# A change to a kernel

A Trainium2 kernel in raw Bass. Each change is traced through the code before it is run; then its result is given, and at the end why.

## The inputs

From the reference program:

~~~python
D_MODEL = 1024
BATCH = 1
SEQ = 256
DEPTH = 1
D_MIX = D_MODEL
D_MLSTM = D_MIX // 2
D_DIFF = D_MIX - D_MLSTM
ML_HEADS = 4
ML_HD = D_MLSTM // ML_HEADS
CONV_W = 4
CHUNK = 128
DA_HEADS = 4
DA_VD = D_DIFF // DA_HEADS
DA_QD = DA_VD // 2
Q_BLOCK = 128
REL_BUCKETS = 32
REL_MAX_DIST = 128
N_GROUPS = 4
EXP_PER_GROUP = 8
N_EXPERTS = N_GROUPS * EXP_PER_GROUP
TOP_K_FINE = 2
D_FF_EXP = 512
EPS = 1e-6
SUBLN_EPS = 1e-5
IN_COLS = 3 * D_MLSTM + 3 * D_DIFF
DEPTH_2 = 2
PLE_DIM = 256
D_FF = 2816
ROPE_THETA = 10000.0
RET_THETA = 10000.0
N_NORMS = 7
A_HEADS = 4
A_DK = 128
A_DV = 128
A_CHUNK = 64
B_Q_HEADS = 8
B_KV_HEADS = 2
B_HEAD_DIM = 64
B_WINDOW = 128
B_BLOCK = 128
C_HEADS = 4
C_DK = 256
C_DV = 512
C_CHUNK = 128
N_EVEN = (DEPTH_2 + 1) // 2
N_ODD = DEPTH_2 // 2
A_KW = A_HEADS * A_DK
A_VW = A_HEADS * A_DV
B_QW = B_Q_HEADS * B_HEAD_DIM
B_KW = B_KV_HEADS * B_HEAD_DIM
EVEN_IN = 2 * A_KW + 2 * A_VW + B_QW + 2 * B_KW
EVEN_OUT = A_VW + B_QW
C_KW = C_HEADS * C_DK
def setup_inputs(seed=0):
    out = dict(first_inputs(seed))
    for name, value in second_inputs(seed + 1).items():
        if name != "x":
            out[name + "_2"] = value
    return out
def setup_inputs(seed=0):
    import zlib
    import numpy as np
    out = dict(_drawn_inputs(seed))
    spreads = {}
    factors = {'b_rg': 3.401,
     'b_re': 3.521,
     'hgrn_lb_2': 6.872,
     'conv_b': 5.058,
     'm_norm_g': 3.312,
     'm_skip': 12.664,
     'da_norm_g': 2.976,
     'norm2_g': 2.815}
    for name, (base, spread) in spreads.items():
        noise = np.random.default_rng([zlib.crc32(name.encode()), seed]).standard_normal(out[name].shape)
        drawn = base * np.exp(spread * noise) if base else spread * noise
        out[name] = __import__('jax').numpy.asarray(drawn.astype(out[name].dtype))
    for name, factor in factors.items():
        out[name] = (out[name] * factor).astype(out[name].dtype)
    return out
~~~

## The kernel

This version passes the check below. Parts that the changes do not touch are left out, as marked.

~~~python
from contextlib import ExitStack
import numpy as np
import concourse.bass as bass
from concourse import mybir
ALU = mybir.AluOpType
ACT = mybir.ActivationFunctionType
F32 = mybir.dt.float32
F32R = mybir.dt.float32r
I32 = mybir.dt.int32
AX = mybir.AxisListType.X
P = 128
T = 256
NT = T // P
D = 1024
# ... lines 15 to 17 left out
NH = 4
# ... lines 19 to 29 left out
COLS = {}
# ... lines 31 to 81 left out
def two_block_kernel(nc, a, out):
# ... lines 83 to 86 left out
    with ctx:
# ... lines 88 to 90 left out
        def sig(name):
            if name not in signals:
                signals[name] = ctx.enter_context(nc.semaphore(name))
            return signals[name]
# ... lines 95 to 100 left out
        ah, al = aa[:, :, 0, :], aa[:, :, 1, :]
        x = sb("x", [P, NT, D])
        arena_at = (nc.sbuf_base + 31) // 32 * 32
        arena = sb("arena", [P, 12288])
        scr = sb("scr", [P, 2048])
# ... lines 106 to 110 left out
        sm = sb("sm", [P, 176])
        nrounds_i = sb("nrounds_i", [1, 8], I32)
        acc = ctx.enter_context(nc.psum_tensor("acc", [P, 4, 512], F32))
        pw = ctx.enter_context(nc.psum_tensor("pw", [P, 4, 512], F32))
        def two(ap):
            return ap.rearrange("p (c t) -> p c t", c=2)
        def cst(name):
            c0, n = COLS[name]
# ... lines 119 to 121 left out
        ident = cst("ident")
        rd = ah[:, :, :].bitcast(F32)
# ... lines 124 to 135 left out
        dlog = [a_.rearrange("p (c j) -> p c j", c=2) for a_ in (scr[:, 0:768], arena[:, 8192:8960])]
        dmix, dmixT = scr[:, 768:1152], scr[:, 1152:1536]
# ... lines 138 to 165 left out
        vb = arena[:, 5376:5632].rearrange("p (t n) -> p t n", t=NT)
        qr, kr = arena[:, 5632:6656], arena[:, 6656:7168]
        kd, bsum, eb, ks = (arena[:, 7680 + 1024 * k:8704 + 1024 * k] for k in range(4))
        oh = bsum.rearrange("p (t h d) -> p t h d", t=NT, h=NH)
        swl = [scr[:, 384 * k:384 * (k + 1)] for k in range(2)]
        swt = [scr[:, 768 + 384 * k:768 + 384 * (k + 1)] for k in range(2)]
# ... lines 172 to 178 stand in the diff
        junk1 = arena[:, 8192:10240].rearrange("p (t d) -> p t d", t=NT)
        junk = arena[:, 4096:6144].rearrange("p (t d) -> p t d", t=NT)
        diag = arena[:, 6144:6400].rearrange("p (t n) -> p t n", t=NT)
        sg = arena[:, 0:2048].rearrange("p (t d) -> p t d", t=NT)
        pt = arena[:, 2048:2560].rearrange("p (t n) -> p t n", t=NT)
        pp = arena[:, 8192:10240].rearrange("p (t d) -> p t d", t=NT)
        def cols_unit(w, c0):
            return w[:, c0:c0 + 256].rearrange("(k p) n -> p k n", p=P)
# ... lines 187 to 190 left out
        PAIRS = E // 2
        PU = 2 * RING
        M_SLOT = [4, 5, 10, 11, 0, 6, 1, 7, 2, 8, 3, 9]
        UB, n = {}, 0
        for l in range(2):
            for name, count in (("ffn1", 33), ("mix_in", 11 if l == 0 else 24), ("mix_out", 4 if l == 0 else 8),
                                ("ffn2", 33), ("ple_proj", 1), ("ple_gate", 4)):
                UB[(l, name)] = n
# ... lines 199 to 202 left out
        def small_col(k):
            return vcol[:, P + k:P + k + 1]
        V_CW, V_CB, V_MG, V_SK, V_DA, V_LB, V_HG, V_RG = 0, 16, 20, 24, 28, 29, 37, 38
        class Waits:
            def __init__(self, eng):
                self.eng, self.seen = eng, {}
            def more(self, name, n=1):
                self.seen[name] = self.seen.get(name, 0) + n
                self.eng.wait_ge(sig(name), self.seen[name])
            def passed(self, name, n=1):
                self.seen[name] = self.seen.get(name, 0) + n
        @block.sync
        def _(sp):
# ... lines 216 to 233 left out
            def expert_unit(n, x, dst_slot=None, landed="m_landed"):
                if n < 8:
                    wt = (a["w_eg"], a["w_eu"])[n % 2]
# ... lines 237 to 314 left out
        def _(pool):
# ... lines 316 to 342 left out
            pool.dma_start(scratch_dram, brow[0:NH, :].unsqueeze(1).broadcast_to([NH, P, 384])).then_inc(sig("bias_stored"), 16)
# ... lines 344 to 354 left out
            for l in range(2):
# ... lines 356 to 359 left out
                else:
                    pos_dst = scr[:, 512:768].bitcast(I32)
# ... lines 362 to 364 left out
                    small(sinks, bass.AP(a["attn_sinks_2"].tensor, 0, [[0, P], [1, 8]]), "pos")
                else:
                    small(cB[:, 0:DECAYS.shape[1]], a["decays"], "pos")
                w.more("gain_free")
                gain(a["norm_g_2"], (l * 7 + 3) * D)
# ... lines 370 to 377 stand in the diff
                      a["p_2"][l].rearrange("b (t p) n -> p (b t) n", p=P), "p_loaded")
                w.more("gain_free")
                gain(a["norm_g_2"], (l * 7 + 6) * D)
        def diff_out(w, mm, pe, h):
            w.more("weights_ready")
            for t in range(3):
                last = pe.transpose(acc[:, 2, t * P:(t + 1) * P], dmix[:, t * P:(t + 1) * P], ident)
# ... lines 385 to 389 left out
            v0, v1 = vd[:, 0, h * P:(h + 1) * P], vd[:, 1, h * P:(h + 1) * P]
            mm(b[:, 0:P], dmixT[:, 0:P], v0)
            mm(b[:, P:T], dmixT[:, P:2 * P], v0, True, False)
            mm(b[:, P:T], dmixT[:, 2 * P:3 * P], v1, False, True).then_inc(sig("heads_ready"), 1)
        @block.tensor
        def _(pe):
            w = Waits(pe)
            def mm(out, lhs, rhs, start=True, stop=True):
                return pe.matmul(out, lhs, rhs, start=start, stop=stop, skip_group_check=True)
# ... lines 399 to 404 left out
            def features(ep, u, bank, lo=0, n=2, it=0, per=0, arriving=False):
                unit_ready(ep, u, it, per)
                s = u % RING
                for m in range(lo, lo + n):
                    for k in range(KC):
                        if arriving and m == lo and k != 1:
                            w.more("act_ready", 2 if k == 0 else 1)
                        c = k * 256 + m * P
                        last = mm3(pw[:, bank, (m - lo) * T:(m - lo + 1) * T], wh[:, s, c:c + P], wl[:, s, c:c + P],
                                   ah[:, k, :], al[:, k, :], k == 0, k == KC - 1)
                return last
# ... lines 416 to 426 left out
            def tokens(ep, u, bank, c0=0, n=256, at=0):
                unit_ready(ep, u)
                s = u % RING
                for t in range(NT):
                    for k in range(KC):
                        last = mm3(pw[:, bank, at + t * n:at + (t + 1) * n], ah[:, k, t * P:(t + 1) * P],
                                   al[:, k, t * P:(t + 1) * P], wh[:, s, k * 256 + c0:k * 256 + c0 + n],
                                   wl[:, s, k * 256 + c0:k * 256 + c0 + n], k == 0, k == KC - 1)
                return last
            def rows(ep, u, chunk, start, stop, it=0, per=0, final=False, dst=acc, tile="first_tile"):
                unit_ready(ep, u, it, per)
                s = u % RING
                order = [(kk, t) for kk in range(2) for t in range(NT)]
                for kk, t in sorted(order, key=lambda a_: a_[1]) if final else order:
                    for half in range(2):
                        c = kk * D + half * 512
                        last = mm3(dst[:, 2 * t + half, :], ah[:, chunk + kk, t * P:(t + 1) * P],
                                   al[:, chunk + kk, t * P:(t + 1) * P], wh[:, s, c:c + 512], wl[:, s, c:c + 512],
                                   start and kk == 0, stop and kk == 1)
                    if final and (kk, t) == (1, 0):
                        last.then_inc(sig(tile), 1)
                return last.then_inc(sig(f"{ep}_used"), 1)
            def last_rows(ep, units, ready, tile="first_tile"):
                for u, _ in units:
                    unit_ready(ep, u)
                for t in range(NT):
                    for i, (u, chunk) in enumerate(units):
                        if t == 0:
                            ready(i)
                        s = u % RING
                        for kk in range(2):
                            for half in range(2):
                                c = kk * D + half * 512
                                last = mm3(acc[:, 2 * t + half, :], ah[:, chunk + kk, t * P:(t + 1) * P],
                                           al[:, chunk + kk, t * P:(t + 1) * P], wh[:, s, c:c + 512], wl[:, s, c:c + 512],
                                           False, i == 1 and kk == 1)
                        if t == 1:
                            last.then_inc(sig(f"{ep}_used"), 1)
                    if t == 0:
                        last.then_inc(sig(tile), 1)
# ... lines 467 to 552 left out
            for h in range(NH):
# ... lines 554 to 558 left out
                b, wt = pw[:, 2 + h % 2, :], mw[h % 2]
# ... lines 560 to 643 left out
            def down(i):
                for j in range(2):
                    for e in range(2):
                        landed(8 + 2 * j + e, i)
                    for cc in range(2):
                        c = 2 * j + cc
                        for half in range(2):
                            for e in range(2):
                                n = 8 + 2 * j + e
                                slot = 2 * RING + n - 8 if isinstance(i, int) else M_SLOT[n]
                                wt = mring[:, slot, cc * D + half * 512:cc * D + (half + 1) * 512]
# ... lines 655 to 704 left out
            pairs = nr * PAIRS + PAIRS
# ... lines 706 to 708 left out
            pe.sem_inc(sig("b_used"), RING)
# ... lines 710 to 769 left out
            def even():
# ... lines 771 to 819 left out
                def pairs(h):
                    if h >= 2:
                        w.more("pairs_used")
                    b = pw[:, h % 2, :]
                    q = qs[:, h * T:(h + 1) * T]
                    for m in range(4):
                        for n in range(2 * (m // 2), 4):
                            if n <= m:
                                lhs = ks[:, h * T + m * 64:h * T + m * 64 + 64]
                            elif n == m + 1:
                                lhs = kd[:, h * T + m * 64:h * T + m * 64 + 64]
                            else:
                                v = {(0, 2): 0, (0, 3): 1, (1, 3): 2}[(m, n)]
                                lhs = eb[:, v * T + h * 64:v * T + h * 64 + 64]
                            c = n * 64 + (P if m >= 2 else 0)
                            last = mm(b[64 * (m % 2):64 * (m % 2) + 64, c:c + 64], lhs, q[:, n * 64:n * 64 + 64])
                    last.then_inc(sig("pairs_ready"), 1)
                pairs(0)
                pairs(1)
                w.more("act_ready", 2)
                for h in range(NH):
                    if h + 2 < NH:
                        pairs(h + 2)
# ... lines 843 to 845 left out
                    b, wt = pw[:, 2 + h % 2, :], swl[h % 2]
                    v0, v1 = ia[:, 0, h * P:(h + 1) * P], ia[:, 1, h * P:(h + 1) * P]
                    mm(b[:, 0:P], wt[:, 0:P], v0)
                    mm(b[:, P:T], wt[:, P:T], v0, True, False)
                    mm(b[:, P:T], wt[:, T:T + P], v1, False, True).then_inc(sig("heads_ready"), 1)
                w.passed("pairs_used", 2)
                w.more("heads_copied", 2)
                o0 = UB[(0, "mix_out")]
                rows("b", o0, 4, True, False)
                rows("b", o0 + 1, 6, False, False)
                turn_heads(oh, pw[:, 0:2, :])
                w.more("act_ready", 4)
                last_rows("b", ((o0 + 2, 0), (o0 + 3, 2)), lambda i: None)
# ... lines 859 to 912 stand in the diff
                    w.more("consts", 16)
                    even()
                else:
                    odd()
                ffn(l, 2, 2 * l + 1)
                ple(l)
        def num_copy(w, act, h):
            w.more("heads_ready")
            src = pw[:, 2 + h % 2, 0:258].rearrange("p (t d) -> p t d", t=NT)
            act.activation(sm[:, 32:40].rearrange("p (t h) -> p t h", t=NT)[:, :, h:h + 1], src[:, :, P:P + 1],
                           ACT.Copy).then_inc(sig("den_copied"), 1)
            act.wait_ge(sig("den_copied"), h + 1)
            act.activation(ob[:, :, h, :], src[:, :, 0:P], ACT.Copy).then_inc(sig("heads_copied"), 1)
        @block.scalar
        def _(act):
            w = Waits(act)
            def split(ep, u, it=0, per=0):
                act.wait_ge(sig(f"{ep}_landed{u % RING}"), 16 * ((per // RING) * it + (u // RING + 1)))
                act.activation(wh[:, u % RING, :], raw[:, u % RING, :], ACT.Copy).then_inc(sig(f"{ep}_hi"), 1)
            def used(ep, u, it=0, per=0):
                act.wait_ge(sig(f"{ep}_used"), per * it + (u + 1 + RING))
            def rms(scale=1.0, bias=0.0, src=None, n=2):
                w.more("meansq_ready")
                act.activation(sm[:, 12:12 + n], sm[:, 10:10 + n] if src is None else src, ACT.Sqrt,
                               scale=scale, bias=bias).then_inc(sig("rms_ready"), 1)
            def norm_in(col):
                rms()
                w.more("rstd_ready")
                act.activation(scr[:, D:2 * D], x[:, 1, :], ACT.Copy, scale=sm[:, 15:16]).then_inc(sig("xn_ready"), 1)
                highs(col, KC)
            def highs(col, n, chunk=0):
                for c in range(n):
# ... lines 945 to 947 left out
                    act.activation(ah[:, chunk + c, :], src, ACT.Copy, scale=1.0 if col is None else col(c)).then_inc(sig("high"), 1)
# ... lines 949 to 953 left out
            act.activation(sm[:, 12:13], sm[:, 10:11], ACT.Sqrt).then_inc(sig("rms_ready"), 1)
            act.wait_ge(sig("x1_loaded"), 16)
            act.activation(junk1[:, 1, :], x[:, 1, :], ACT.Square, accum_out=sm[:, 11:12]).then_inc(sig("act_step"), 1)
            w.more("act_step")
            act.activation(sm[:, 13:14], sm[:, 11:12], ACT.Sqrt, scale=1.0 / D, bias=sm[:, 168:169]).then_inc(sig("rms_ready"), 1)
            split("a", 0)
            w.more("gains_turned")
            act.activation(vcol[:, 0:P], acc[:, 2, 0:P], ACT.Copy).then_inc(sig("vcol"), 1)
            w.more("vcol")
            highs(lambda c: vcol[:, 112 + c:113 + c], KC)
            def evac_in(u):
                used("a", u)
                src = pw[:, u % 4, :]
                if u in (4, 5):
                    act.activation(pF[:, u * 512:(u + 1) * 512], src, ACT.Sigmoid).then_inc(sig("proj_evac"), 1)
# ... lines 969 to 1020 left out
            for h in range(NH):
                w.more("exponents_ready", 2)
                for c in range(2):
                    k = 96 + 4 * (h % 2) + c
                    lo = dlog[h % 2]
                    act.activation(lo[:, c, 0:P], lo[:, c, 0:P], ACT.Exp, bias=sm[:, k:k + 1],
                                   accum_out=sm[:, k + 8:k + 9]).then_inc(sig("exponentials"), 1)
                    act.activation(lo[:, c, P:P + T], lo[:, c, P:P + T], ACT.Exp, bias=sm[:, k + 2:k + 3],
                                   accum_out=sm[:, k + 10:k + 11]).then_inc(sig("exponentials"), 1)
# ... lines 1030 to 1036 left out
            for h in range(NH):
                act.activation(ah[:, 4 + h, :], pw[:, h // 2, (h % 2) * T:(h % 2 + 1) * T], ACT.Copy,
                               scale=sm[:, 93:94]).then_inc(sig("high"), 1)
# ... lines 1040 to 1078 left out
            def eps_col(factor):
                return sm[:, 169:170] if factor == 4.0 else sm[:, 168:169]
            def sum_root(t, factor=1.0):
                w.more("sum_ready")
                act.activation(sm[:, 12 + t:13 + t], sm[:, 10 + t:11 + t], ACT.Sqrt, scale=factor / D,
                               bias=eps_col(factor)).then_inc(sig("rms_ready"), 1)
            def square_x(t):
                for half in range(2):
                    w.more("x_new")
                    part = slice(half * 512, (half + 1) * 512)
                    act.activation(junk[:, t, part], x[:, t, part], ACT.Square,
                                   accum_out=sm[:, 152 + 2 * t + half:153 + 2 * t + half]).then_inc(sig("squares"), 1)
# ... lines 1091 to 1132 left out
            def residual_rms(u, factor, normed=True):
                sqrt_table()
                for t in range(NT):
# ... lines 1136 to 1139 left out
                    for half in range(2):
                        if half == 1:
                            w.more("gained")
                        act.activation(junk[:, t, half * 512:(half + 1) * 512], acc[:, 2 * t + half, :], ACT.Square,
                                       accum_out=sm[:, 152 + 2 * t + half:153 + 2 * t + half]).then_inc(sig("squares"), 1)
# ... lines 1145 to 1147 left out
            def gated_rms(u, normed):
                for t in range(NT):
# ... lines 1150 to 1157 left out
                    for half in range(2):
                        w.more("ple_y")
                        act.activation(junk[:, t, half * 512:(half + 1) * 512], sg[:, t, half * 512:(half + 1) * 512], ACT.Square,
                                       accum_out=sm[:, 152 + 2 * t + half:153 + 2 * t + half]).then_inc(sig("squares"), 1)
# ... lines 1162 to 1169 left out
            def ple(l):
                w.passed("x_new", 4)
                v0 = UB[(l, "ple_proj")]
# ... lines 1173 to 1182 left out
            def even():
# ... lines 1184 to 1188 left out
                def evac(j):
                    used("b", u0 + j)
                    src = pw[:, j % 4, :]
                    tt = src.rearrange("p (t n) -> p t n", t=NT)
                    if j in (4, 5):
                        ins = act.activation(ia[:, :, (j - 4) * 256:(j - 3) * 256], tt, ACT.Copy)
                    elif j == 10:
                        act.activation(kb, src[:, 0:T], ACT.Copy).then_inc(sig("kb"), 1)
                        w.more("kb")
                        ins = act.activation(vb, src[:, T:2 * T].rearrange("p (t n) -> p t n", t=NT), ACT.Copy)
                    else:
                        c0 = j * 512 if j < 4 else (j - 2) * 512
                        func = {0: ACT.Silu, 1: ACT.Sigmoid, 3: ACT.Silu, 4: ACT.Copy}[j // 2]
                        ins = act.activation(arena[:, c0:c0 + 512], src, func)
                    ins.then_inc(sig("proj_evac"), 1)
                for j in range(3, 11):
                    split("b", u0 + j)
                    evac(j - 3)
                    if j == 7:
                        w.more("dve_result")
                        act.activation(kd, fk, ACT.Ln).then_inc(sig("act_result"), 1)
                    if j == 8:
                        w.more("dve_result")
                        b16 = bsum.rearrange("p (g c) -> p g c", c=64)
                        act.activation(eb, bsum, ACT.Exp).then_inc(sig("act_result"), 1)
                        act.activation(ks, bsum, ACT.Exp, scale=-1.0).then_inc(sig("act_result"), 1)
                        act.activation(sm[:, 136:152].unsqueeze(2), b16[:, :, 63:64], ACT.Exp).then_inc(sig("act_result"), 1)
                        w.more("dve_result")
                        act.activation(kd, kd, ACT.Exp).then_inc(sig("act_result"), 1)
                for j in range(8, 11):
                    evac(j)
                for j in range(4):
                    split("b", UB[(0, "mix_out")] + j)
                for h in range(8):
                    k = 96 + 8 * (h % 2)
                    w.more("exponents_ready")
                    for t, (c0, n) in enumerate(((0, P), (P, T))):
                        e = swl[h % 2][:, c0:c0 + n]
                        act.activation(e, e, ACT.Exp, bias=sm[:, k + t:k + t + 1], accum_out=sm[:, k + 2 + t:k + 3 + t]).then_inc(sig("exponentials"), 1)
                    act.activation(sm[:, k + 4:k + 6], sm[:, k:k + 2], ACT.Exp, bias=sinks[:, h:h + 1]).then_inc(sig("exponentials"), 1)
                    if h >= 1:
                        w.more("weights_turned_psum")
                        act.activation(swt[(h - 1) % 2], acc[:, (h - 1) % 2, 0:384], ACT.Copy).then_inc(sig("weights_turned"), 1)
                w.more("weights_turned_psum")
                act.activation(swt[1], acc[:, 1, 0:384], ACT.Copy).then_inc(sig("weights_turned"), 1)
                w.more("sw_out", 2)
                for b in range(2):
                    act.activation(ah[:, 4 + 2 * b:6 + 2 * b, :], two(pw[:, 2 + b, :]), ACT.Copy).then_inc(sig("high"), 1)
                for h in range(NH):
                    w.more("heads_ready")
                    act.activation(oh[:, :, h, :], pw[:, 2 + h % 2, 0:T].rearrange("p (t d) -> p t d", t=NT), ACT.Copy).then_inc(sig("heads_copied"), 1)
                w.more("dve_result")
                act.activation(sm[:, 72:80], sm[:, 64:72], ACT.Sqrt).then_inc(sig("act_result"), 1)
                for h in range(NH):
                    w.more("head_gated")
                    act.activation(ah[:, h, :], ga[:, h * T:(h + 1) * T], ACT.Copy).then_inc(sig("high"), 1)
                ahead(UB[(0, "ffn2")], 2)
                residual_rms(UB[(0, "mix_out")] + 3, 1.0)
            def odd():
                u0 = UB[(1, "mix_in")]
                norm_in(lambda c: norm_col(1, 2, c))
# ... lines 1250 to 1282 stand in the diff
                residual_rms(o0 + 7, 1.0)
            for l in range(2):
                ffn(l, 1, 2 * l)
                (even, odd)[l]()
                ffn(l, 2, 2 * l + 1)
                ple(l)
        @block.vector
        def _(dve):
            w = Waits(dve)
            def then(ins, name="dve_step", n=1):
                ins.then_inc(sig(name), 1)
                w.more(name, n)
            def split(ep, u, it=0, per=0):
                dve.wait_ge(sig(f"{ep}_hi"), per * it + (u + 1))
                dve.tensor_tensor(wl[:, u % RING, :], raw[:, u % RING, :], wh[:, u % RING, :].bitcast(F32),
                                  ALU.subtract).then_inc(sig(f"{ep}_lo"), 1)
            def mean_square(eps=EPS):
                for t in range(NT):
                    dve.tensor_tensor_reduce(scr[:, t * D:(t + 1) * D], x[:, t, :], x[:, t, :], 1.0 / D, eps,
                                             ALU.mult, ALU.add, sm[:, 10 + t:11 + t]).then_inc(sig("dve_step"), 1)
                w.more("dve_step", 2)
                dve.sem_inc(sig("meansq_ready"), 1)
            def norm_in(col):
                mean_square()
                w.more("rms_ready")
                then(dve.reciprocal(sm[:, 14:16], sm[:, 12:14]))
                dve.sem_inc(sig("rstd_ready"), 1)
                dve.tensor_scalar(scr[:, 0:D], x[:, 0, :], sm[:, 14:15], None, ALU.mult).then_inc(sig("xn_ready"), 1)
                w.passed("xn_ready", 2)
                lows(col, KC)
            def lows(col, n, chunk=0):
                for c in range(n):
# ... lines 1315 to 1317 left out
                    hi = rd[:, chunk + c, :]
                    if col is None:
                        ins = dve.tensor_tensor(al[:, chunk + c, :], src, hi, ALU.subtract)
                    else:
                        ins = dve.scalar_tensor_tensor(al[:, chunk + c, :], src, col(c), hi, ALU.mult, ALU.subtract)
                    ins.then_inc(sig("act_ready"), 1)
# ... lines 1324 to 1331 left out
            for t in range(NT):
                w.more("rms_ready")
                then(dve.reciprocal(sm[:, 14 + t:15 + t], sm[:, 12 + t:13 + t]))
                dve.tensor_scalar(scr[:, t * D:(t + 1) * D], x[:, t, :], sm[:, 14 + t:15 + t], None, ALU.mult).then_inc(sig("xn_ready"), 1)
# ... lines 1336 to 1342 left out
            def convolution():
                w.more("proj_evac", 2)
                w.more("vcol")
                for s in range(4):
                    for c in range(4):
                        src, dst = pF[:, F_C + c * T:F_C + (c + 1) * T], cact[:, c * T:(c + 1) * T]
                        tap = small_col(V_CW + (3 - s) * 4 + c)
                        if s == 0:
                            ins = dve.tensor_scalar(dst, src, tap, small_col(V_CB + c), ALU.mult, ALU.add)
                        else:
                            ins = dve.scalar_tensor_tensor(dst[:, s:T], src[:, 0:T - s], tap, dst[:, s:T], ALU.mult, ALU.add)
# ... lines 1354 to 1370 left out
                dve.tensor_scalar(g_i, acc[0:NH, 0, 0:T], gbias[0:NH, 0:1], None, ALU.add).then_inc(sig("dve_step"), 1)
# ... lines 1372 to 1406 left out
                dve.tensor_scalar(e[:, 0:T], mrow, sm[:, 16 + h:17 + h], 0.0, ALU.subtract, ALU.max).then_inc(sig("dve_step"), 1)
# ... lines 1408 to 1420 left out
                dve.scalar_tensor_tensor(mw[h % 2], pw[:, h % 2, 0:384], P ** -0.5, e, ALU.mult, ALU.mult).then_inc(sig("dve_step"), 1)
# ... lines 1422 to 1451 left out
                dve.tensor_tensor(src, src, bc(sm[:, 80:88]), ALU.mult).then_inc(sig("heads_normed"), 1)
# ... lines 1453 to 1461 left out
                dve.tensor_tensor(al[:, h, :], arena[:, F_C + h * T:F_C + (h + 1) * T], rd[:, h, :], ALU.subtract).then_inc(sig("act_ready"), 1)
            w.more("btile", 16)
            def diff_soft(h):
# ... lines 1465 to 1468 left out
                for t, (c0, n) in enumerate(((0, P), (P, T))):
                    bias = btile[:, h, T - n:T].unsqueeze(1).broadcast_to([P, 2, n])
                    dve.scalar_tensor_tensor(lo[:, :, c0:c0 + n], b[:, :, c0:c0 + n], 64 ** -0.5, bias, ALU.mult, ALU.add).then_inc(sig("dve_step"), 1)
# ... lines 1472 to 1486 left out
                    dve.tensor_scalar(lo[:, 1, c0:c0 + n], lo[:, 1, c0:c0 + n], sm[:, 113 + 2 * t:114 + 2 * t], None, ALU.mult).then_inc(sig("dve_step"), 1)
# ... lines 1488 to 1529 left out
                dve.tensor_tensor(lr[:, t, :], acc[:, 0, t * 36:(t + 1) * 36], br, ALU.add).then_inc(sig("dve_step"), 1)
# ... lines 1531 to 1582 left out
                dve.scalar_tensor_tensor(pos_all[:, t, 0:32], masks[:, t, :], -BIG, acc[:, 1, t * 32:(t + 1) * 32], ALU.mult, ALU.add).then_inc(sig("dve_step"), 1)
# ... lines 1584 to 1591 left out
                dve.tensor_scalar(pos_all[:, :, r * 32:(r + 1) * 32], pos_all[:, :, 0:32], -float(r * CAP), None, ALU.add).then_inc(sig("dve_step"), 1)
                dve.tensor_copy(gate_all[:, :, r * 32:(r + 1) * 32], gate_all[:, :, 0:32]).then_inc(sig("dve_step"), 1)
                dve.tensor_scalar(rt[:, 256 + r:257 + r], rt[:, 256:257], r * CAP + 0.5, None, ALU.is_gt).then_inc(sig("dve_step"), 1)
# ... lines 1595 to 1674 left out
                    dve.tensor_tensor(scr[:, t * D:t * D + 512], acc[:, 2 * t, :], gb[:, 0:512], ALU.mult).then_inc(sig("dve_step"), 1)
# ... lines 1676 to 1699 left out
                        dve.tensor_tensor(scr[:, t * D + h * 512:t * D + (h + 1) * 512], sg[:, t, part], gb[:, part], ALU.mult).then_inc(sig("dve_step"), 1)
# ... lines 1701 to 1750 left out
            def ple(l):
                v0 = UB[(l, "ple_proj")]
# ... lines 1753 to 1781 left out
            def even():
# ... lines 1783 to 1791 left out
                    dve.tensor_scalar(fk, fk, -1.0, 1.0, ALU.mult, ALU.add).then_inc(sig("dve_step"), 1)
# ... lines 1793 to 1800 left out
                def decayed():
                    w.more("act_result", 4)
                    dve.tensor_tensor(qs, qs, eb, ALU.mult).then_inc(sig("dve_step"), 1)
                    dve.tensor_tensor(ks, ks, fk, ALU.mult).then_inc(sig("dve_step"), 1)
                    dve.tensor_tensor(kd, kd, fk, ALU.mult).then_inc(sig("dve_step"), 1)
                    w.more("dve_step", 3)
                    dec = sm[:, 136:152].rearrange("p (h n) -> p h n", n=4)
                    kd4 = kd.rearrange("p (h n c) -> p h n c", n=4, c=64)
                    far = [eb[:, v * T:(v + 1) * T].rearrange("p (h c) -> p h c", h=NH) for v in range(3)]
                    def by(n):
                        return dec[:, :, n:n + 1].broadcast_to([P, NH, 64])
                    dve.tensor_tensor(far[2], kd4[:, :, 1, :], by(2), ALU.mult).then_inc(sig("dve_step"), 1)
                    dve.tensor_tensor(far[0], kd4[:, :, 0, :], by(1), ALU.mult).then_inc(sig("dve_step"), 1)
                    w.more("dve_step", 2)
                    then(dve.tensor_tensor(far[1], far[0], by(2), ALU.mult))
                    dve.sem_inc(sig("hgrn_ready"), 1)
# ... lines 1817 to 1822 left out
                            dve.tensor_scalar(f, f, sm[:, 128 + h:129 + h], sm[:, 124 + h:125 + h], ALU.mult, ALU.add).then_inc(sig("dve_step"), 1)
# ... lines 1824 to 1838 left out
                dve.tensor_tensor(v4(tmp, 4), q_psum, over(sin, 4), ALU.mult).then_inc(sig("dve_step"), 1)
                dve.tensor_tensor(v4(qr, 4), v4(qb, 4), over(cos, 4), ALU.mult).then_inc(sig("dve_step"), 1)
                dve.tensor_tensor(v4(kr, 2), v4(acc[:, 2, :], 2), over(cos, 2), ALU.mult).then_inc(sig("dve_step"), 1)
                dve.tensor_tensor(v4(scr[:, 1024:1536], 2), v4(acc[:, 3, :], 2), over(sin, 2), ALU.mult).then_inc(sig("dve_step"), 1)
                w.more("dve_step", 4)
                dve.tensor_tensor(qr, qr, tmp, ALU.add).then_inc(sig("dve_step"), 1)
                dve.tensor_tensor(kr, kr, scr[:, 1024:1536], ALU.add).then_inc(sig("dve_step"), 1)
                w.more("dve_step", 2)
                dve.sem_inc(sig("roped"), 1)
                def soft(h):
# ... lines 1849 to 1855 left out
                    for t, (c0, n) in enumerate(((0, P), (P, T))):
                        dve.reduce_max(sm[:, k + t:k + t + 1], lo[:, c0:c0 + n], AX).then_inc(sig("dve_step"), 1)
# ... lines 1858 to 1860 left out
                for h in range(8):
# ... lines 1862 to 1869 left out
                        dve.tensor_scalar(e, e, sm[:, k + 6 + t:k + 7 + t], None, ALU.mult).then_inc(sig("dve_step"), 1)
                    w.more("dve_step", 2)
                    dve.sem_inc(sig("weights_ready"), 1)
# ... lines 1873 to 1876 left out
                for b in range(2):
                    dve.tensor_tensor(al[:, 4 + 2 * b:6 + 2 * b, :], two(pw[:, 2 + b, :]),
                                      rd[:, 4 + 2 * b:6 + 2 * b, :], ALU.subtract).then_inc(sig("act_ready"), 1)
                for h in range(NH):
                    w.more("pairs_ready")
                    if h >= 2:
                        w.more("heads_ready")
                    then(dve.tensor_tensor(swl[h % 2], pw[:, h % 2, 0:384], cst("mask3"), ALU.mult))
                    dve.sem_inc(sig("pairs_used"), 1)
                    dve.sem_inc(sig("weights_ready"), 1)
                w.more("heads_ready", 2)
# ... lines 1888 to 1890 left out
                for h in range(NH):
                    g = ga[:, h * T:(h + 1) * T]
                    dve.scalar_tensor_tensor(g, pw[:, h // 2, (h % 2) * T:(h % 2 + 1) * T], small_col(V_HG), g, ALU.mult, ALU.mult).then_inc(sig("head_gated"), 1)
                for h in range(NH):
                    w.more("high")
                    dve.tensor_tensor(al[:, h, :], ga[:, h * T:(h + 1) * T], rd[:, h, :], ALU.subtract).then_inc(sig("act_ready"), 1)
                ahead(UB[(0, "ffn2")], 2)
                add_normed(UB[(0, "mix_out")] + 3)
            def odd():
                u0 = UB[(1, "mix_in")]
                norm_in(lambda c: norm_col(1, 2, c), u0 + 2)
                dve.sem_inc(sig("pos_space"), 1)
                trig(1, cst("freq_c"))
                _, _, cos, sin = rope[1]
                def turn(c):
                    x1, x2 = (arena[:, (2 * c + k) * T:(2 * c + k + 1) * T] for k in range(2))
                    t1, t2 = scr[:, 512:768], scr[:, 768:1024]
                    dve.tensor_tensor(t1, x2, sin, ALU.mult).then_inc(sig("dve_step"), 1)
                    dve.tensor_tensor(t2, x1, sin, ALU.mult).then_inc(sig("dve_step"), 1)
                    w.more("dve_step", 2)
                    dve.tensor_tensor(x1, x1, cos, ALU.mult).then_inc(sig("dve_step"), 1)
                    dve.tensor_tensor(x2, x2, cos, ALU.mult).then_inc(sig("dve_step"), 1)
                    w.more("dve_step", 2)
# ... lines 1914 to 1958 stand in the diff
                add_normed(o0 + 7)
            for l in range(2):
                ffn(l, 1, 2 * l)
                (even, odd)[l]()
                ffn(l, 2, 2 * l + 1)
# ... lines 1964 to 1983 left out
~~~

## The check

Each version is built for the chip and then run in the instruction-level simulator with its race detector on. The run must end, and the outputs must be finite and agree with the reference within bounds. A version can fail by a data race, a semaphore race, a deadlock, NaN or inf, wrong values, a read of memory that it has not written, or a refusal by the build. The simulator fills memory that was never written with NaN and refuses most reads of bytes that still belong to an earlier tile.

## Change 1, to the kernel above

~~~diff
--- before.py
+++ after.py
@@ -172,7 +172,7 @@
         vo = arena[:, 4096:8192].rearrange("p (t n) -> p t n", t=NT)
         go = arena[:, 8192:12288]
         oo = arena[:, 0:4096].rearrange("p (g d) -> p g d", g=8)
-        ratt = [scr[:, 512 + 384 * k:896 + 384 * k] for k in range(2)]
+        ratt = [scr[:, 1280 + 384 * k:1664 + 384 * k] for k in range(2)]
         rope = ((arena[:, 7168:7424], arena[:, 7680:7936], arena[:, 7168:7424], arena[:, 7424:7680]),
                 (scr[:, 512:768], scr[:, 768:1024], scr[:, 0:256], scr[:, 256:512]))
         trig_in = (arena[:, 7936:8192], scr[:, 1024:1280])
@@ -370,8 +370,9 @@
                 if l == 1:
                     for b in range(8):
                         w.more("out_high")
-                        pool.tensor_tensor(al[:, 2 * b:2 * b + 2, :], two(go[:, b * 512:(b + 1) * 512]),
-                                           rd[:, 2 * b:2 * b + 2, :], ALU.subtract).then_inc(sig("act_ready"), 1)
+                        c = (2 * b + 8) % 16
+                        pool.tensor_tensor(al[:, c:c + 2, :], two(go[:, b * 512:(b + 1) * 512]),
+                                           rd[:, c:c + 2, :], ALU.subtract).then_inc(sig("act_ready"), 1)
                 w.more("gain_free")
                 gain(a["norm_g_2"], (l * 7 + 5) * D)
                 small(arena[:, 2048:2560].rearrange("p (t n) -> p t n", t=NT),
@@ -859,54 +860,59 @@
             def odd():
                 u0 = UB[(1, "mix_in")]
                 turn_normed()
-                for j in range(24):
-                    if j >= 4:
-                        w.more("proj_evac")
-                    last = tokens("b", u0 + j, j % 4) if 8 <= j < 16 else features("b", u0 + j, j % 4, arriving=j == 0)
-                    last.then_inc(sig("b_used"), 1)
-                w.more("proj_evac", 4)
-                w.more("roped")
                 def pairs(h):
+                    w.more("roped")
                     if h >= 2:
                         w.more("pairs_used")
-                    b = pw[:, h % 2, :]
+                    b = acc[:, h % 2, :]
                     for part, (s0, c0, n) in enumerate(((0, 0, T), (P, T, P))):
                         for cc in range(2):
                             k = arena[:, 2048 + (2 * h + cc) * T + s0:2048 + (2 * h + cc) * T + s0 + P]
                             q = arena[:, (2 * h + cc) * T + T - n:(2 * h + cc + 1) * T]
                             last = mm(b[:, c0:c0 + n], k, q, cc == 0, cc == 1)
                     last.then_inc(sig("pairs_ready"), 1)
-                pairs(0)
-                pairs(1)
-                for h in range(NH):
-                    if h + 2 < NH:
-                        pairs(h + 2)
+                def attended(h):
                     w.more("weights_ready")
+                    w.more("v_copied", 2)
                     if h >= 1:
                         w.more("ro_copied", 2)
                     wt = ratt[h % 2]
                     v0, v1 = vo[:, 0, h * 512:(h + 1) * 512], vo[:, 1, h * 512:(h + 1) * 512]
-                    mm(pw[:, 2, :], wt[:, 0:P], v0)
-                    mm(pw[:, 3, :], wt[:, P:T], v0, True, False)
-                    mm(pw[:, 3, :], wt[:, T:T + P], v1, False, True).then_inc(sig("heads_ready"), 1)
+                    mm(acc[:, 2, :], wt[:, 0:P], v0)
+                    mm(acc[:, 3, :], wt[:, P:T], v0, True, False)
+                    mm(acc[:, 3, :], wt[:, T:T + P], v1, False, True).then_inc(sig("heads_ready"), 1)
+                def turn_head(h):
+                    w.more("heads_normed")
+                    if h >= 1:
+                        w.more("ry", 4)
+                    for cc in range(4):
+                        for t in range(NT):
+                            last = pe.transpose(pw[:, 2 + cc // 2, (cc % 2) * T + t * P:(cc % 2) * T + (t + 1) * P],
+                                                oo[:, t * 4 + h, cc * P:(cc + 1) * P], ident)
+                        if cc % 2:
+                            last.then_inc(sig("ro_turned"), 1)
+                for j in range(24):
+                    if j >= 2:
+                        w.more("proj_evac")
+                    last = tokens("b", u0 + j, j % 2) if 8 <= j < 16 else features("b", u0 + j, j % 2, arriving=j == 0)
+                    last.then_inc(sig("b_used"), 1)
+                    if j in (12, 14, 16, 18):
+                        pairs((j - 12) // 2)
+                    if j in (13, 15, 17, 19):
+                        attended((j - 13) // 2)
+                    if j >= 21:
+                        turn_head(j - 21)
+                w.more("proj_evac", 2)
                 w.passed("pairs_used", 2)
                 w.more("ro_copied", 2)
-                for c in range(16):
-                    if c % 4 == 0:
-                        w.more("heads_normed")
-                    for t in range(NT):
-                        src = oo[:, t * 4 + c // 4, (c % 4) * P:(c % 4 + 1) * P]
-                        if c >= 8 and c % 2 == 0 and t == 0:
-                            w.more("ry", 2)
-                        last = pe.transpose(pw[:, (c // 2) % 4, (c % 2) * T + t * P:(c % 2) * T + (t + 1) * P], src, ident)
-                    if c % 2:
-                        last.then_inc(sig("ro_turned"), 1)
-                w.passed("ry", 8)
                 o0 = UB[(1, "mix_out")]
                 for j in range(6):
                     w.more("act_ready")
-                    rows("b", o0 + j, 2 * j, j == 0, False)
-                last_rows("b", ((o0 + 6, 12), (o0 + 7, 14)), lambda i: w.more("act_ready"))
+                    rows("b", o0 + j, (2 * j + 8) % 16, j == 0, False)
+                    if j == 0:
+                        turn_head(3)
+                last_rows("b", ((o0 + 6, 4), (o0 + 7, 6)), lambda i: w.more("act_ready"))
+                w.passed("ry", 4)
             for l in range(2):
                 ffn(l, 1, 2 * l)
                 if l == 0:
@@ -1250,33 +1256,47 @@
                 trig(1)
                 def evac(j):
                     used("b", u0 + j)
-                    src = pw[:, j % 4, :]
+                    src = pw[:, j % 2, :]
                     if 8 <= j < 16:
-                        ins = act.activation(vo[:, :, (j - 8) * 256:(j - 7) * 256], src.rearrange("p (t n) -> p t n", t=NT), ACT.Copy)
+                        act.activation(vo[:, :, (j - 8) * 256:(j - 7) * 256], src.rearrange("p (t n) -> p t n", t=NT), ACT.Copy).then_inc(sig("v_copied"), 1)
+                        w.more("v_copied")
+                        act.sem_inc(sig("proj_evac"), 1)
                     else:
                         c0 = j * 512 if j < 8 else 8192 + (j - 16) * 512
-                        ins = act.activation(arena[:, c0:c0 + 512], src, ACT.Copy if j < 8 else ACT.Silu)
-                    ins.then_inc(sig("proj_evac"), 1)
+                        act.activation(arena[:, c0:c0 + 512], src, ACT.Copy if j < 8 else ACT.Silu).then_inc(sig("proj_evac"), 1)
+                def head_copies(h):
+                    w.more("heads_ready")
+                    for t in range(NT):
+                        g = t * 4 + h
+                        act.activation(oo[:, g, :], acc[:, 2 + t, :], ACT.Copy).then_inc(sig("ro_saved"), 1)
+                        w.more("ro_saved")
+                        act.activation(acc[:, 2 + t, :], acc[:, 2 + t, :], ACT.Square, accum_out=sm[:, 136 + g:137 + g]).then_inc(sig("ro_copied"), 1)
+                    w.more("ro_copied", 2)
+                def out_high(h):
+                    for b in (2 * h, 2 * h + 1):
+                        w.more("ry", 2)
+                        c = (2 * b + 8) % 16
+                        act.activation(ah[:, c:c + 2, :], two(go[:, b * 512:(b + 1) * 512]), ACT.Copy).then_inc(sig("out_high"), 1)
+                o0 = UB[(1, "mix_out")]
                 for j in range(3, 24):
                     split("b", u0 + j)
                     evac(j - 3)
-                for j in range(21, 24):
-                    evac(j)
-                o0 = UB[(1, "mix_out")]
-                for j in range(4):
-                    split("b", o0 + j)
-                for h in range(NH):
-                    w.more("heads_ready")
-                    for t in range(NT):
-                        g = t * 4 + h
-                        act.activation(oo[:, g, :], pw[:, 2 + t, :], ACT.Copy).then_inc(sig("ro_saved"), 1)
-                        act.activation(scr[:, 1536:2048], pw[:, 2 + t, :], ACT.Square, accum_out=sm[:, 136 + g:137 + g]).then_inc(sig("ro_copied"), 1)
-                        w.more("ro_copied")
-                    act.activation(sm[:, 144 + h:152:4], sm[:, 136 + h:144:4], ACT.Sqrt, scale=1.0 / 512,
-                                   bias=eps_col(1.0)).then_inc(sig("act_result"), 1)
-                for b in range(8):
-                    w.more("ry", 2)
-                    act.activation(ah[:, 2 * b:2 * b + 2, :], two(go[:, b * 512:(b + 1) * 512]), ACT.Copy).then_inc(sig("out_high"), 1)
+                    if j in (16, 18, 20, 22):
+                        head_copies((j - 16) // 2)
+                    if j == 22:
+                        act.activation(sm[:, 144:152], sm[:, 136:144], ACT.Sqrt, scale=1.0 / 512,
+                                       bias=sm[:, 168:169]).then_inc(sig("act_result"), 1)
+                evac(21)
+                split("b", o0)
+                evac(22)
+                out_high(0)
+                split("b", o0 + 1)
+                evac(23)
+                out_high(1)
+                split("b", o0 + 2)
+                out_high(2)
+                split("b", o0 + 3)
+                out_high(3)
                 for j in range(4, 8):
                     split("b", o0 + j)
                 ahead(UB[(1, "ffn2")], 2)
@@ -1914,45 +1934,47 @@
                     dve.tensor_tensor(x1, x1, t1, ALU.subtract).then_inc(sig("dve_step"), 1)
                     dve.tensor_tensor(x2, x2, t2, ALU.add).then_inc(sig("dve_step"), 1)
                     w.more("dve_step", 2)
-                for j in range(3, 24):
-                    split("b", u0 + j)
-                    if j == 13:
-                        w.more("proj_evac", 8)
-                    if 13 <= j < 21:
-                        turn(j - 13)
-                dve.sem_inc(sig("roped"), 1)
-                o0 = UB[(1, "mix_out")]
-                w.more("proj_evac", 16)
                 def decayed(h):
                     w.more("pairs_ready")
                     if h >= 2:
                         w.more("heads_ready")
                     dec = cB[:, h * T:(h + 1) * T]
                     wt = ratt[h % 2]
-                    dve.tensor_tensor(wt[:, 0:T], pw[:, h % 2, 0:T], dec, ALU.mult).then_inc(sig("dve_step"), 1)
-                    dve.tensor_tensor(wt[:, T:T + P], pw[:, h % 2, T:T + P], dec[:, 0:P], ALU.mult).then_inc(sig("dve_step"), 1)
+                    dve.tensor_tensor(wt[:, 0:T], acc[:, h % 2, 0:T], dec, ALU.mult).then_inc(sig("dve_step"), 1)
+                    dve.tensor_tensor(wt[:, T:T + P], acc[:, h % 2, T:T + P], dec[:, 0:P], ALU.mult).then_inc(sig("dve_step"), 1)
                     w.more("dve_step", 2)
                     dve.sem_inc(sig("pairs_used"), 1)
                     dve.sem_inc(sig("weights_ready"), 1)
                 def normed(h):
-                    w.more("act_result")
-                    r = sm[:, 144 + h:152:4]
-                    then(dve.reciprocal(r, r))
                     o = oo.rearrange("p (t h) d -> p t h d", t=NT)[:, :, h, :]
-                    dve.tensor_tensor(o, o, r.unsqueeze(2).broadcast_to([P, NT, 512]), ALU.mult).then_inc(sig("heads_normed"), 1)
-                decayed(0)
+                    dve.tensor_tensor(o, o, sm[:, 144 + h:152:4].unsqueeze(2).broadcast_to([P, NT, 512]), ALU.mult).then_inc(sig("heads_normed"), 1)
+                def gated(h):
+                    for b in (2 * h, 2 * h + 1):
+                        w.more("ro_turned")
+                        for c in (2 * b, 2 * b + 1):
+                            g = go[:, c * T:(c + 1) * T]
+                            dve.scalar_tensor_tensor(g, pw[:, 2 + b % 2, (c % 2) * T:(c % 2 + 1) * T], small_col(V_RG + c % 4), g,
+                                                     ALU.mult, ALU.mult).then_inc(sig("ry"), 1)
+                o0 = UB[(1, "mix_out")]
+                for j in range(3, 24):
+                    split("b", u0 + j)
+                    if j == 10:
+                        w.more("proj_evac", 8)
+                    if 10 <= j < 18:
+                        turn((j - 10) // 2 + 4 * (j % 2))
+                        if j % 2:
+                            dve.sem_inc(sig("roped"), 1)
+                    if j in (16, 18, 20, 22):
+                        decayed((j - 16) // 2)
+                w.more("act_result")
+                then(dve.reciprocal(sm[:, 144:152], sm[:, 144:152]))
                 for h in range(NH):
-                    if h + 1 < NH:
-                        decayed(h + 1)
+                    normed(h)
+                for h in range(NH):
+                    w.more("proj_evac", 2 if h else 10)
+                    gated(h)
                     split("b", o0 + h)
-                    normed(h)
                 w.more("heads_ready", 2)
-                for b in range(8):
-                    w.more("ro_turned")
-                    for c in (2 * b, 2 * b + 1):
-                        g = go[:, c * T:(c + 1) * T]
-                        dve.scalar_tensor_tensor(g, pw[:, b % 4, (c % 2) * T:(c % 2 + 1) * T], small_col(V_RG + c % 4), g,
-                                                 ALU.mult, ALU.mult).then_inc(sig("ry"), 1)
                 for j in range(4, 8):
                     split("b", o0 + j)
                 ahead(UB[(1, "ffn2")], 2)
~~~

### Trace

1. Hunks in order.
 - `ratt` moves from scr 512–1280 to scr 1280–2048.
 - Pool: the `al`/`rd` chunk becomes `(2*b+8)%16`.
 - PE `odd`: projections use pw banks 0–1, pairs use acc 0–1, heads use acc 2–3, transposes use pw 2–3. All but the last head's transposes are interleaved in one j loop. `roped` is waited per head, `v_copied` is new, and mix_out chunks are permuted.
 - ACT `odd`: V copies signal `v_copied` and then `proj_evac`. `head_copies` squares in place in acc, one Sqrt covers sm 144–152, and `out_high` is interleaved with the last evacuations.
 - DVE `odd`: turns run at j=10..17, `decayed` at 16, 18, 20, 22, then `normed`, `gated` and splits.

2. Projection banks. Unit j writes `pw[:, j % 2, :]`. For j=2 the wait is proj_evac +1 (evac 0), and for j=23 it is +22 (evac 0..21, so bank 1's unit 21 is out). Afterwards `w.more("proj_evac", 2)` makes 24, matching 24 evacuations. DVE waits 8+10+2+2+2=24. Closed.

3. Can the sequencer's `act.sem_inc(sig("proj_evac"), 1)` overtake a copy? The Trainium skill's PSUM page warns that a sequencer increment does not wait for engine work. Here `w.more("v_copied")` precedes it, and the copy carries that increment. ACT is FIFO, so evac 7 is also finished before evac 8's increment. Later evacuations (16 on) issue after the sem_inc. Closed.

4. Turns. `(j - 10) // 2 + 4 * (j % 2)` gives j=10→0, 11→4, 12→1, 13→5, 16→3, 17→7. `turn(c)` takes arena chunks 2c and 2c+1, so 0 and 4 are head 0's q (0–512) and k (2048–2560). `roped` rises at 11, 13, 15, 17, after each turn's last `w.more("dve_step", 2)`. The four calls of `pairs` each take one. The proj_evac wait of 8 at j=10 is met by ACT loop 10, which runs `split(10)` then evac(7). No cycle.

5. First attention trip, for deadlock. `PU = 2 * RING`, beside M_SLOT's twelve entries with top slot 11, suggests RING=6.
 - PE: unit 12, pairs(0), unit 13, attended(0).
 - DVE 16: split(16) needs ACT's split(16), which follows evac(12). Then decayed(0) needs pairs(0), already issued after unit 12.
 - attended(0) needs that weight and v_copied 2 (units 8 and 9, evacuated in ACT loops 11 and 12).
 - ACT 16 runs evac(13) before `head_copies(0)`, and unit 13 precedes attended(0).
 
 All proceed.

6. Middle and last trips. Unit 15 needs evac(13), done before head_copies(0). attended(1) needs DVE 18. Its split(18) needs ACT 18, reached once head_copies(0) ends. Unit 16 needs evac(14). pairs(2) needs pairs_used 1 and roped 3, both earlier. At the end, attended(3) after unit 19 needs DVE 22. split(22) on ACT precedes evac(19), so DVE receives its high half. Weight slot 22 needs unit 16 used, which PE passed. ro_copied waits at attended 1, 2, 3 are 2, 4, 6, and 8 before rows. Closed.

7. Does `oo` overwrite live q or k? `oo` group g occupies arena 512g. For head h, groups h and 4+h are exactly that head's q and k. `heads_ready` follows pairs(h) on PE, where matmuls complete in order, and other heads' turns touch other chunks. V lies at 4096–8192 and gates at 8192–12288. Disjoint or ordered.

8. Scratch. Turn temporaries are scr 512–1024, cos/sin scr 0–512, trig input 1024–1280. New `ratt` is 1280–1664 and 1664–2048. ACT's old junk at 1536–2048 is gone: the square now writes `acc[:, 2 + t, :]`. ratt[0] is reused at h=2 after heads_ready 1. Internals of `trig` are left out, but the DVE uses its results before decayed. Closed on the printed lines.

9. The in-place square. The copy into `oo` increments `ro_saved`, which is waited before the square. Its output is fp32, which ScalarE may write to PSUM. The next attended waits ro_copied and starts with start=True, so leftover squares are overwritten. In bank 3 only the second product accumulates, after a fresh first. pairs(h) occupies a different bank from heads 2–3, and `pairs_used` follows both DVE reads. No bank conflict.

10. Statistics. Sums sit at 136+t*4+h. After four heads, one Sqrt makes eight roots and one `act_result`; DVE waits one. The reciprocal is waited through `then`, and `sm[:, 144 + h:152:4]` picks h and h+4, the two token tiles. The same epsilon column, 168, is used.

11. Output phase. turn_head(0) follows unit 21; heads_normed 1 comes after DVE split(23), available from ACT 23. gated(0) waits proj_evac 18, which includes gates 16 and 17. Is DVE split(o0) stuck before gated(1)? ACT does `evac(21)` then `split("b", o0)`, and neither needs gated(1), so no.
 - turn_head(1) waits ry 4, turn_head(2) ry 8.
 - ACT split(o0+1) follows out_high(0), needing only ry 4; evac(23) follows.
 - Unit 23 needs evac(21), not 22.
 - gated(2) follows DVE split(o0+1), already possible.
 - rows(0) needs act_ready 1, which follows gated(0); turn_head(3) then waits ry 12 from gated(2), which precedes split(o0+2).
 - gated(3) needs proj_evac 24, done before out_high(1).
 
 No cycle.

12. Bank reuse in pw 2–3: each turn_head waits the preceding head's four ry. The DVE reads bank 2 while PE writes bank 3. ro_turned is 8 against 8 and ry 16 against PE's 12 plus a passed 4. Pool's last act_ready follows out_high 8, hence ry 16, covering the passed wait.

13. Is the normalised input in ah 0–7 destroyed early? Blocks b=0..3 go to chunks 8–15. b=4 goes to 0 and is reached only in out_high(2), after `evac(23)` waited for unit 23. Pool's al writes follow out_high. Rows read (2j+8)%16 = 8,10,12,14,0,2, then 4 and 6: the same blocks and weight units. Closed.

14. Weight slots: split(o0) reuses unit 18's slot, and evac(18) waited for that use. o0+1, o0+2 and o0+3 reuse 19, 20 and 21, each after its evacuation. DVE follows through b_hi. acc banks 0–1 are free for rows(0) because weights_ready 4 was waited, 2–3 because ro_copied 8 was.

15. Forecast: no fault found. The riskiest access is the early overwrite of ah 0–7, closed by `evac(23)` before out_high(2). Next is the interleaved three-engine wait order, which unwinds in steps 5, 6 and 11. What remains is hidden code, such as scratch inside `trig` or a further waiter on `roped`. The change should pass.

Verdict before the run: it passes the check (chance of passing: 84 in 100).

### Result

The version passed the check. It also gave the right result on a Trainium2 chip.

## Why change 1 passed

A near version deadlocked:

~~~text
DeadlockException: Deadlock detected!
simulate(): machine quiescent with 41 timeline(s) still parked — deadlock:
  core 0 I-6001: parked on SemWait { wait: SyncWait { sync_type: semaphore, id: 214, ant_name: Some("ry"), wait_mode: sem_ge_imm, wait_value: Some(4), wait_reg: None }, receive_overhead_ns: 29 }
  core 0 I-675: parked on SemWait { wait: SyncWait { sync_type: semaphore, id: 130, ant_name: Some("b_used"), wait_mode: sem_ge_imm, wait_value: Some(149), wait_reg: None }, receive_overhead_ns: 0 }
[cut]
~~~

From that version to this one:

~~~diff
--- before.py
+++ after.py
@@ -371,6 +371,7 @@
                     for b in range(8):
                         w.more("out_high")
-                        pool.tensor_tensor(al[:, 2 * b:2 * b + 2, :], two(go[:, b * 512:(b + 1) * 512]),
-                                           rd[:, 2 * b:2 * b + 2, :], ALU.subtract).then_inc(sig("act_ready"), 1)
+                        c = (2 * b + 8) % 16
+                        pool.tensor_tensor(al[:, c:c + 2, :], two(go[:, b * 512:(b + 1) * 512]),
+                                           rd[:, c:c + 2, :], ALU.subtract).then_inc(sig("act_ready"), 1)
                 w.more("gain_free")
                 gain(a["norm_g_2"], (l * 7 + 5) * D)
@@ -908,8 +909,8 @@
                 for j in range(6):
                     w.more("act_ready")
-                    rows("b", o0 + j, 2 * j, j == 0, False)
+                    rows("b", o0 + j, (2 * j + 8) % 16, j == 0, False)
                     if j == 0:
                         turn_head(3)
-                last_rows("b", ((o0 + 6, 12), (o0 + 7, 14)), lambda i: w.more("act_ready"))
+                last_rows("b", ((o0 + 6, 4), (o0 + 7, 6)), lambda i: w.more("act_ready"))
                 w.passed("ry", 4)
             for l in range(2):
@@ -1275,5 +1276,6 @@
                     for b in (2 * h, 2 * h + 1):
                         w.more("ry", 2)
-                        act.activation(ah[:, 2 * b:2 * b + 2, :], two(go[:, b * 512:(b + 1) * 512]), ACT.Copy).then_inc(sig("out_high"), 1)
+                        c = (2 * b + 8) % 16
+                        act.activation(ah[:, c:c + 2, :], two(go[:, b * 512:(b + 1) * 512]), ACT.Copy).then_inc(sig("out_high"), 1)
                 o0 = UB[(1, "mix_out")]
                 for j in range(3, 24):
@@ -1969,6 +1971,6 @@
                 for h in range(NH):
                     normed(h)
-                w.more("proj_evac", 16)
                 for h in range(NH):
+                    w.more("proj_evac", 2 if h else 10)
                     gated(h)
                     split("b", o0 + h)
~~~

The change interleaves the gating with the last projections, and that order could most easily have closed into a cycle. On the PE, `turn_head(1)` sits after unit 22 and before unit 23, and waits `w.more("ry", 4)`. Those four increments come from `gated(0)`. In the passing version the DVE waits `w.more("proj_evac", 2 if h else 10)`. With the earlier 8 this makes 18 before `gated(0)`, which covers evac 0 to 17, so the gates of units 16 and 17 that head 0 reads are in place.

The near version waited `w.more("proj_evac", 16)`, that is 24, before any head. The 24th increment is evac(23), which needs unit 23. Unit 23 stands behind `turn_head(1)`, which needs `gated(0)`. ACT closes a second cycle: `out_high(0)` waits for ry before `evac(23)`.

The message shows a wait on `ry` at 4. That is likely `turn_head(1)`, since `out_high(0)` would park at 2 first. The parked `b_used` wait is likely a weight load starved by the stopped PE; the message does not name it. The deciding rule comes from the code: an engine cannot pass a wait whose increment lies behind that same wait.

The trace in hindsight. The forecast was right. Step 11 decided it. It gives `gated(0)` the count 18, lets `turn_head(1)` wait for ry 4 and places unit 23 after evac(21), so nothing before unit 23 needs evac(23). Step 2's sum 8+10+2+2+2=24 recounts correctly. Steps 6, 12 and 13 recount as well: ro_copied 2, 4, 6, 8; ry 12 waited and 4 passed; chunks 8, 10, 12, 14, 0, 2, 4, 6.

Step 15 ranked the wait order second, behind the overwrite of ah 0–7, yet the near version failed on the wait order. Step 5's RING=6 was inferred, and step 8 leaves the inside of `trig` unseen. The pass settles the doubt about `trig` for the simulator; the separate chip result was also right.

To carry over. When gating is interleaved with the last projections, follow each semaphore wait to the instruction that makes its last increment, and check that this instruction does not stand behind a wait that needs the gating's own result. Wait only for the units the head reads.
